# A change to a kernel

A Trainium2 kernel in Tile. Each change is traced through the code before it is run; then its result is given, and at the end why.

## The inputs

From the reference program:

~~~python
D_MODEL = 1024
BATCH = 1
SEQ = 128
DEPTH = 2
DEC_BATCH = 1
DEC_SEQ = 256
PAST_LEN = 128
GRID_W = 64
N_HEADS = 8
QK_NOPE = 64
QK_ROPE = 32
V_HEAD = 64
Q_LORA = 384
KV_LORA = 256
AXIS_ROPE = QK_ROPE // 2
ROPE_THETA = 10000.0
Q_BLOCK = 128
W_CONF = D_MODEL // 4
CONF_K = 31
W_SC = D_MODEL // 4
SC_K = 3
W_FN = D_MODEL // 4
FN_GROUPS = 4
FN_GROUP_W = W_FN // FN_GROUPS
N_BRANCH = 4
FF_HIDDEN = ((8 * D_MODEL // 3 + 255) // 256) * 256
EPS = 1e-6
OFF_QA = 0
OFF_KVA = OFF_QA + Q_LORA
OFF_CONF = OFF_KVA + KV_LORA + QK_ROPE
OFF_SC = OFF_CONF + 2 * W_CONF
OFF_FN = OFF_SC + 3 * W_SC
OFF_GATE = OFF_FN + W_FN
IN_COLS = OFF_GATE + N_BRANCH * D_MODEL
kernel_name = 'hybrid_mla_conv_fourier_diffusion_step'
_drawn_inputs = setup_inputs
def setup_inputs(seed: int = 0) -> dict:
    key = jax.random.key(seed)
    ks = iter(jax.random.split(key, 40))
    def nrm(shape, scale):
        return jax.random.normal(next(ks), shape, jnp.float32) * scale
    def gain(shape):
        return 1.0 + nrm(shape, 0.02)
    d = D_MODEL
    return {
        'x_prompt': nrm((BATCH, SEQ, d), 1.0),
        'x_sample': nrm((DEC_BATCH, DEC_SEQ, d), 1.0),
        'cache_ckv': nrm((DEC_BATCH, DEPTH, PAST_LEN, KV_LORA), 1.0),
        'cache_krope': nrm((DEC_BATCH, DEPTH, PAST_LEN, QK_ROPE), 1.0),
        'c': nrm((DEC_BATCH, d), 1.0),
        'c_ctx': nrm((d,), 1.0),
        'w_ada': nrm((DEPTH, d, 6 * d), 0.5 * d ** -0.5),
        'b_ada': nrm((DEPTH, 6 * d), 0.01),
        'g_norm1': gain((DEPTH, d)),
        'g_norm2': gain((DEPTH, d)),
        'w_in': nrm((DEPTH, d, IN_COLS), d ** -0.5),
        'g_qa': gain((DEPTH, Q_LORA)),
        'w_qb': nrm((DEPTH, Q_LORA, N_HEADS * (QK_NOPE + QK_ROPE)), Q_LORA ** -0.5),
        'g_kva': gain((DEPTH, KV_LORA)),
        'w_kvb': nrm((DEPTH, KV_LORA, N_HEADS * (QK_NOPE + V_HEAD)), KV_LORA ** -0.5),
        'w_o_mla': nrm((DEPTH, N_HEADS * V_HEAD, d), (N_HEADS * V_HEAD) ** -0.5),
        'w_conf_dw': nrm((DEPTH, CONF_K, W_CONF), CONF_K ** -0.5),
        'b_conf_dw': nrm((DEPTH, W_CONF), 0.01),
        'g_conf_ln': gain((DEPTH, W_CONF)),
        'b_conf_ln': nrm((DEPTH, W_CONF), 0.01),
        'w_conf_pw': nrm((DEPTH, W_CONF, d), W_CONF ** -0.5),
        'w_sc_conv': nrm((DEPTH, SC_K, W_SC), SC_K ** -0.5),
        'w_sc_out': nrm((DEPTH, W_SC, d), W_SC ** -0.5),
        'w_fn': nrm((DEPTH, W_FN, d), W_FN ** -0.5),
        'w_out': nrm((DEPTH, d, d), d ** -0.5),
        'w_ffn_gate': nrm((DEPTH, d, FF_HIDDEN), d ** -0.5),
        'w_ffn_up': nrm((DEPTH, d, FF_HIDDEN), d ** -0.5),
        'w_ffn_down': nrm((DEPTH, FF_HIDDEN, d), FF_HIDDEN ** -0.5),
        'g_final': gain((d,)),
    }
def setup_inputs(seed=0):
    import zlib
    import numpy as np
    out = dict(_drawn_inputs(seed))
    spreads = {}
    factors = {'cache_ckv': 5.12,
     'cache_krope': 8.0,
     'b_ada': 3.076,
     'g_norm1': 2.845,
     'g_norm2': 6.742,
     'g_qa': 8.0,
     'g_kva': 7.691,
     'b_conf_dw': 23.988,
     'g_conf_ln': 53.297,
     'b_conf_ln': 182.823,
     'g_final': 20.052}
    for name, (base, spread) in spreads.items():
        noise = np.random.default_rng([zlib.crc32(name.encode()), seed]).standard_normal(out[name].shape)
        drawn = base * np.exp(spread * noise) if base else spread * noise
        out[name] = __import__('jax').numpy.asarray(drawn.astype(out[name].dtype))
    for name, factor in factors.items():
        out[name] = (out[name] * factor).astype(out[name].dtype)
    return out
~~~

## The kernel

This version passes the check below. Parts that the changes do not touch are left out, as marked.

~~~python
from collections import deque
from contextlib import ExitStack
import numpy as np
import concourse.bass as bass
import concourse.tile as tile
from concourse import mybir
from concourse._compat import with_exitstack
from concourse.masks import make_identity
F32 = mybir.dt.float32
F32R = mybir.dt.float32r
AF = mybir.ActivationFunctionType
ALU = mybir.AluOpType
AX = mybir.AxisListType
D = 1024
DEPTH = 2
TP = 128
TS = 256
TT = TP + TS
NH = 8
FF = 2816
EPS = 1e-6
THIRDS = ((0, 7), (7, 14), (14, 22))
ADA_GAP = 2
PE_MODS = ((0, 2), (0, 4), (0, 3), (0, 5), (1, 5))
ROW_MODS = ((1, 1), (1, 0), (1, 2), (1, 4), (1, 3))
ROW_RATE = 0.78
FIRST_PREP = ("p1 w p2", "s0 s1 p3", "w s2 s3", "p4 w s4 p5 s5", "s6 s7 p6 w", "p7 w")
FIRST_ADA = (2, 1, 2, 2, 0, 0)
N_RAW = 7
N_SPLIT = 3
AHEAD = 2
GATE_BUDGET = 1.8
BRANCHES = ((3, "w_fn", 2, 1), (2, "w_sc_out", 2, 0), (0, "w_o_mla", 4, 5), (1, "w_conf_pw", 2, 3))
N_R = 30
N_F = 24
PP = slice(0, TP)
SS = slice(TP, TT)
def _rope_perm():
    d = np.arange(32)
    return np.where(d % 16 < 8, d + 8, d - 8)
def _first_cols():
    raw = 640 + np.arange(32)
    tiles = [t * 128 + np.arange(128) for t in range(5)]
    return tiles + [np.concatenate([raw, raw, raw, raw[_rope_perm()]])]
def _layer_blocks(l):
    ar = np.arange(128)
    out = []
    def win(c0):
        return c0 + ar
    def tile8(tag, w, cols):
        for k in range(8):
            out.append((tag, w, l, k, cols))
    def k_outer(tag, tiles):
        for k in range(6):
            for w, cols in tiles:
                out.append((tag, w, l, k, cols))
        for w, cols in tiles:
            for k in (6, 7):
                out.append((tag, w, l, k, cols))
    k_outer("ko", [("w_in", cols) for cols in _first_cols()])
    for t in (2, 3, 0, 1):
        tile8("conf", "w_in", win(672 + t * 128))
    for t in (2, 4, 0, 3, 5, 1):
        tile8("sc", "w_in", win(1184 + t * 128))
    for t in range(2):
        tile8("fn", "w_in", win(1952 + t * 128))
    for h in range(NH):
        rope = h * 96 + 64 + np.arange(32)
# ... lines 69 to 79 left out
    for br, w, nk, lag in BRANCHES:
        for o in range(8 + lag):
            if o < 8:
                tile8("gate", "w_in", win(2208 + br * D + o * 128))
            if o >= lag:
                for k in range(nk):
                    out.append(("y", w, l, k, win((o - lag) * 128)))
    for o in range(8):
        tile8("wo", "w_out", win(o * 128))
    k_outer("ko", [(w, win(t * 128)) for t in range(3) for w in ("w_ffn_gate", "w_ffn_up")])
    for a, b in THIRDS:
        for t in range(max(a, 3), b):
# ... lines 92 to 101 left out
    bias = deque(("b", k) for k in range(8))
# ... lines 103 to 127 left out
class _Slots:
    def __init__(self, pool, n, shape, dt, name):
        self.free = deque(pool.tile(shape, dt, name=f"{name}{i}") for i in range(n))
    def get(self):
        return self.free.popleft()
    def put(self, *ts):
        self.free.extend(ts)
class _Stream:
    def __init__(self, nc, ws, plan, raw_p, split_p, on_ada, before_chunk, mid_chunk):
        self.nc, self.ws, self.items = nc, ws, plan
        self.raw_p, self.split_p = raw_p, split_p
# ... lines 139 to 144 left out
        self.raw = {}
        self.halves = {}
        self.cur = None
        self.b = 8
        self.extra = {}
        self.issued = {}
        self.mid_done = True
    def _first_unread(self):
        i = self.pos
        limit = self.mains[self.n_split] if self.n_split < len(self.mains) else len(self.items)
        while i < len(self.items) and self.items[i][0] == "m" and i < limit:
            i += 1
        return i
    def load(self):
        top = min(self._first_unread() + N_RAW, len(self.items))
        while self.n_dma < top:
            i = self.n_dma
            n = 768 if self.items[i][0] == "b" else 1024
            t = self.raw_p.tile([128, 1024], F32, name="raw")
            for c in ((0, 512), (512, 1024)) if i == self.mains[0] else ((0, n),):
                self.nc.sync.dma_start(out=t[:, c[0]:c[1]], in_=self.ws[i][:, c[0]:c[1]])
            self.raw[i] = t
            self.issued[i] = self.m
            self.n_dma += 1
            if i in self.extra:
                self.extra.pop(i)()
    def _hi(self):
        i = self.mains[self.n_split]
        self.load()
        r = self.raw[i]
        hi = self.split_p.tile([128, 1024], F32R, name="whi")
        self.nc.scalar.copy(hi, r)
        self.halves[i] = [hi]
    def _split(self):
        i = self.mains[self.n_split]
        if i not in self.halves:
            self._hi()
        hi, r = self.halves[i][0], self.raw.pop(i)
        lo = self.split_p.tile([128, 1024], F32R, name="wlo")
        self.nc.vector.tensor_tensor(out=lo, in0=r, in1=hi.bitcast(F32), op=ALU.subtract)
        self.halves[i].append(lo)
        self.n_split += 1
    def split_next(self):
        self.load()
        self._split()
    def split_first(self):
        r = self.raw.pop(self.mains[0])
        hi, lo = (self.split_p.tile([128, 1024], F32R, name=n) for n in ("whi", "wlo"))
        self.halves[self.mains[0]] = [hi, lo]
        self.n_split = 1
        for n in (slice(0, 512), slice(512, 1024)):
            self.nc.scalar.copy(hi[:, n], r[:, n])
            yield
            self.nc.vector.tensor_tensor(out=lo[:, n], in0=r[:, n], in1=hi[:, n].bitcast(F32), op=ALU.subtract)
            yield
    def used(self):
        if self.b >= 4 and not self.mid_done:
            self.mid_done = True
            self.mid_chunk()
        if self.b < 8 or self.m < 7 or self.n_split == len(self.mains):
            return
        i = self.mains[self.n_split]
        self.load()
        if i in self.raw and self.issued[i] < self.m - 1 and i not in self.halves and self.n_split < self.m + AHEAD + 1:
            self._hi()
    def adas(self, most=99):
        while most and self.pos < len(self.items) and self.items[self.pos][0] != "m":
            most -= 1
            self.load()
            self.on_ada(self.items[self.pos], self.raw.pop(self.pos))
            self.pos += 1
    def chunk(self):
        if not self.mid_done:
            self.mid_chunk()
        self.mid_done = False
# ... lines 220 to 232 left out
        self.b = 0
    def block(self, tag, width=1):
        if self.b == 8:
            self.chunk()
        b = self.b
        assert self.blocks[b][0] == tag, (self.blocks[b][:4], tag)
        self.b += width
        return tuple(t[:, b * 128:(b + width) * 128] for t in self.cur)
class _Tasks:
    def __init__(self):
        self.q = deque()
        self.turn = 0
        self.last = 0
    def add(self, fn, cost=1.0, delay=1, name=None):
        self.q.append((fn, cost, delay, name))
    def first(self, fn, cost=1.0):
        self.q.appendleft((fn, cost, 0, None))
    def run(self, budget):
        self.turn += 1
        fresh = True
        while self.q and self.turn >= self.last + self.q[0][2] and (fresh or self.q[0][1] <= budget):
            fn, cost, _, _ = self.q.popleft()
            fn()
            budget -= cost
            fresh = False
            self.last = self.turn
        return budget
    def until(self, name):
        while any(t[3] == name for t in self.q):
            self.q.popleft()[0]()
        self.last = self.turn
@with_exitstack
def kernel_body(ctx: ExitStack, tc: tile.TileContext, ws, xin, vec, cv, cc, kr, tab_d, dft_d,
                            out_x, out_ckv, out_kr):
    nc = tc.nc
    plan = _plan()
    V0 = _vec_layout()
    const = ctx.enter_context(tc.tile_pool(name="const", bufs=1))
    raw_p = ctx.enter_context(tc.tile_pool(name="raw_p", bufs=N_RAW))
    split_p = ctx.enter_context(tc.tile_pool(name="split_p", bufs=N_SPLIT))
    act_p = ctx.enter_context(tc.tile_pool(name="act_p", bufs=1))
    soft_p = ctx.enter_context(tc.tile_pool(name="soft_p", bufs=2))
    small = ctx.enter_context(tc.tile_pool(name="small", bufs=8))
    tr_p = ctx.enter_context(tc.tile_pool(name="tr_p", bufs=1))
    rt_p = ctx.enter_context(tc.tile_pool(name="rt_p", bufs=1))
    ps_acc = ctx.enter_context(tc.tile_pool(name="ps_acc", bufs=3, space=bass.MemoryType.PSUM))
    ps_s = ctx.enter_context(tc.tile_pool(name="ps_s", bufs=2, space=bass.MemoryType.PSUM))
    ps_t = ctx.enter_context(tc.tile_pool(name="ps_t", bufs=2, space=bass.MemoryType.PSUM))
    ps_a = ctx.enter_context(tc.tile_pool(name="ps_a", bufs=1, space=bass.MemoryType.PSUM))
    F = _Slots(act_p, N_F, [128, 400], F32, "f")
    R = _Slots(act_p, N_R, [128, 386], F32R, "r")
    x = const.tile([128, 8, TT], F32, name="x")
    vecs = const.tile([128, vec.shape[1]], F32, name="vecs")
    tab = const.tile([128, TS], F32, name="tab")
    dft = const.tile([128, 1536], F32, name="dft")
    ident = const.tile([128, 128], F32, name="ident")
    ones = {n: const.tile([128, 128], F32, name=f"ones{n}") for n in (1024, 384, 256)}
    eps = const.tile([128, 1], F32, name="eps")
    silu_c = const.tile([128, 8, 32], F32, name="silu_c")
    c_tmp = const.tile([128, 2, 8, 2], F32, name="c_tmp")
    mod = const.tile([128, DEPTH, 6, 8, 2], F32, name="mod")
    bias0 = const.tile([128, 6, 2], F32, name="bias0")
    gqa_s = const.tile([128, DEPTH, 3], F32, name="gqa_s")
    dw_h = const.tile([128, DEPTH, 2, 31], F32, name="dw_h")
    ln_h = const.tile([128, 2, DEPTH, 2], F32, name="ln_h")
    kT = const.tile([128, NH, 512], F32, name="kT")
    v_sb = const.tile([128, 4, 512], F32, name="v_sb")
    c_row = kT[:, 0:4, :].rearrange("p a b -> p (a b)")
    junk = v_sb.rearrange("p a b -> p (a b)")
    cpad = [const.tile([128, 429], F32, name=f"cpad{i}") for i in range(2)]
    spad = [const.tile([128, 387], F32, name=f"spad{i}") for i in range(2)]
    def vv(name, *shape):
        o, n = V0[name]
        a = vecs[:, o:o + n]
        if len(shape) == 2:
            return a.rearrange("p (a b) -> p a b", a=shape[0])
        if len(shape) == 3:
            return a.rearrange("p (a b c) -> p a b c", a=shape[0], b=shape[1])
        return a
    b_ada = vv("b_ada", DEPTH, 6, 8)
    g_norm = {1: vv("g_norm1", DEPTH, 8), 2: vv("g_norm2", DEPTH, 8)}
    g_qa = vv("g_qa", DEPTH, 3)
    g_kva = vv("g_kva", DEPTH, 2)
    w_dw = vv("w_conf_dw", DEPTH, 2, 31)
    b_dw = vv("b_conf_dw", DEPTH, 2)
    g_ln = vv("g_conf_ln", DEPTH, 2)
    b_ln = vv("b_conf_ln", DEPTH, 2)
    w_sc = vv("w_sc_conv", DEPTH, 2, 3)
    g_fin = vv("g_final")
    c_in = vv("c", 8, 2)
    dve, act, pe, pool = nc.vector, nc.scalar, nc.tensor, nc.gpsimd
    AT = slice(0, TT)
    HALVES = ((PP, 0), (SS, 1))
    def mm(out, lhsT, rhs, start=True, stop=True):
        pe.matmul(out, lhsT=lhsT, rhs=rhs, start=start, stop=stop)
    def mm3(out, w, m, start, stop, n=AT):
        mm(out, w[0], m[0][:, n], start, False)
        mm(out, w[0], m[1][:, n], False, False)
        mm(out, w[1], m[0][:, n], False, stop)
    def tt(out, a, b, op):
        dve.tensor_tensor(out=out, in0=a, in1=b, op=op)
    def ts(out, a, s, op):
        dve.tensor_scalar(out=out, in0=a, scalar1=s, scalar2=None, op0=op)
    def stt(out, a, s, b, op0, op1):
        dve.scalar_tensor_tensor(out=out, in0=a, scalar=s, in1=b, op0=op0, op1=op1)
    def actf(out, a, func, **k):
        act.activation(out=out, in_=a, func=func, **k)
    def tables(name):
        act.preload_act_table_set(name)
    def new_acc():
        return ps_acc.tile([128, 512], F32, name="acc")
    def new_s():
        return ps_s.tile([128, 512], F32, name="sps")
    def new_t():
        return ps_t.tile([128, 512], F32, name="tps")
    def sub_hi(src, hi, lo, n=AT):
        tt(lo[:, n], src, hi[:, n].bitcast(F32), ALU.subtract)
    def split(src, n=AT):
        hi, lo = R.get(), R.get()
        act.copy(hi[:, n], src)
        sub_hi(src, hi, lo, n)
        return hi, lo
    held = []
    def hold(*fns):
        old, held[:] = list(held), fns
        for fn in old:
            fn()
    def split_hi(src, n=AT):
        hi, lo = R.get(), R.get()
        act.copy(hi[:, n], src)
        return (hi, lo), lambda: sub_hi(src, hi, lo, n)
# ... lines 364 to 367 left out
    sh_pad = [None]
    def on_ada(item, raw):
# ... lines 370 to 373 left out
        if k == 0:
            ada_ps[0] = ps_a.tile([128, 512], F32, name="adaps")
        ps = ada_ps[0]
# ... lines 377 to 392 left out
    def c_rows():
        nc.sync.dma_start(out=c_row, in_=cv[:, :].rearrange("r d -> (r d)").partition_broadcast(128))
    def c_rows_tanh():
        actf(junk, c_row, AF.Tanh, scale=0.5)
    def c_rows_silu(r):
        z = c_row[:, r * D:(r + 1) * D]
        stt(z, junk[:, r * D:(r + 1) * D], 1.0, z, ALU.add, ALU.mult)
    def on_row(item, raw):
        _, l, p, t = item
        for r in range(2):
            dve.scalar_tensor_tensor(out=junk[:, 0:D], in0=raw, scalar=0.5, in1=c_row[:, r * D:(r + 1) * D],
                                     op0=ALU.mult, op1=ALU.mult, accum_out=mod[:, l, p, t, r:r + 1])
        if t == 7:
            m = mod[:, l, p]
            tt(m, m, b_ada[:, l, p, :, None].to_broadcast([128, 8, 2]), ALU.add)
            mod_end(l, p, m)
    def mod_end(l, p, m, t=slice(0, 8)):
        if p in (1, 4):
            g = g_norm[1 if p == 1 else 2][:, l, t, None].to_broadcast([128, t.stop - t.start, 2])
            stt(m, m, 1.0, g, ALU.add, ALU.mult)
        elif p == 2:
            ts(m, m, 0.5, ALU.mult)
    def ada_end(item, ps):
        tr = tr_p.tile([128, 256], F32, name="tr")
        if item[0] == "b":
            dve.transpose(out=tr[:, 0:192], in_=ps[:, 0:192])
            dve.tensor_copy(bias0, tr[:, 0:192].rearrange("p (t c) -> p t c", c=32)[:, :, 0:2])
            return
        if item[0] == "h":
            t = slice(4 * item[1], 4 * item[1] + 4)
            dve.transpose(out=tr[:, 0:128], in_=ps[:, 0:128])
            m = mod[:, 0, 1, t]
            tt(m, tr[:, 0:128].rearrange("p (t c) -> p t c", c=32)[:, :, 0:2],
               b_ada[:, 0, 1, t, None].to_broadcast([128, 4, 2]), ALU.add)
            mod_end(0, 1, m, t)
            return
        _, l, p, _ = item
        dve.transpose(out=tr, in_=ps[:, 0:256])
        m = mod[:, l, p]
        tt(m, tr.rearrange("p (t c) -> p t c", c=32)[:, :, 0:2],
           b_ada[:, l, p, :, None].to_broadcast([128, 8, 2]), ALU.add)
        mod_end(l, p, m)
        if p == 0 and l == 0:
            t = F.get()
            sh_pad[0] = t
            dve.memset(t[:, 0:256], 0.0)
            dve.tensor_copy(t[:, 0:256].rearrange("p (k c) -> p k c", c=32)[:, :, 0:2], m)
    def before_chunk():
        urgent.run(9.0)
        for fn in attn_at.get((attn_slot[0], "pe"), ()):
            fn()
    def mid_chunk():
        for fn in attn_at.get((attn_slot[0], "use"), ()):
            fn()
        attn_slot[0] += 1
        slow.run(max(tasks.run(budget[0]), 0.0))
    st = _Stream(nc, ws, plan, raw_p, split_p, on_ada, before_chunk, mid_chunk)
    def proj(tag, hs, out):
        n = len(hs)
        for k in range(n):
            mm3(out, st.block(tag), hs[k], k == 0, k == n - 1)
            st.used()
    def add_sq(src, acc):
        sq = F.get()
        actf(sq[:, AT], src, AF.Square)
        if acc is None:
            return sq
        tt(acc[:, AT], acc[:, AT], sq[:, AT], ALU.add)
        F.put(sq)
        return acc
    def rstd_a(acc, n, ps, start=True):
        mm(ps[:, AT], ones[n], acc[:, AT], start)
        F.put(acc)
        y, a = F.get(), F.get()
        actf(a[:, AT], ps[:, AT], AF.Ln, bias=eps[:, 0:1])
        actf(y[:, AT], a[:, AT], AF.Exp, scale=-0.5)
        return y, a, ps
    def rstd_b(s):
        y, a, ps = s
        tt(a[:, AT], y[:, AT], y[:, AT], ALU.mult)
        stt(a[:, AT], ps[:, AT], EPS, a[:, AT], ALU.add, ALU.mult)
        dve.tensor_scalar(out=a[:, AT], in0=a[:, AT], scalar1=-0.5, scalar2=1.5, op0=ALU.mult, op1=ALU.add)
        tt(y[:, AT], y[:, AT], a[:, AT], ALU.mult)
        F.put(a)
        return y
    norm = {}
    tail_ps = new_t()
    def mods(l, which):
        return (mod[:, l, 1], mod[:, l, 0]) if which == 1 else (mod[:, l, 4], mod[:, l, 3])
    def scale_x(o, src, dst, A):
        for n, j in HALVES:
            ts(dst[:, n], src[:, n], A[:, o, j:j + 1], ALU.mult)
    def x_done(o, l, which):
        xv = x[:, o, :]
        if o == 0:
            tables("natural_log_exp_and_others")
        if which is None:
            xa = F.get()
            ts(xa[:, AT], xv, g_fin[:, o:o + 1], ALU.mult)
            norm["xa", o] = xa
            if o == 7:
                mm(tail_ps[:, AT], ones[1024], norm["ss"][:, AT], True, False)
                norm["ss"] = None
            norm["ss"] = add_sq(xv, norm.get("ss"))
            return
        A, B = mods(l, which)
        xa = F.get()
        scale_x(o, xv, xa, A)
        (hi, lo), low = split_hi(xa[:, AT])
        pool.tensor_copy(hi[:, TT:TT + 2], B[:, o, :])
        pool.tensor_tensor(out=lo[:, TT:TT + 2], in0=B[:, o, :], in1=hi[:, TT:TT + 2].bitcast(F32),
                           op=ALU.subtract)
        norm["xa", o] = xa
        norm["xs", o] = (hi, lo)
        sq = F.get()
        actf(sq[:, AT], xv, AF.Square)
        def add():
            if o == 0:
                norm["ss"] = sq
            else:
                tt(norm["ss"][:, AT], norm["ss"][:, AT], sq[:, AT], ALU.add)
                F.put(sq)
        hold(low, add)
        if o == 7:
            hold()
    def make_h(k, B):
        t = norm.pop(("xa", k))
        hi, lo = R.get(), R.get()
        for n, j in HALVES:
            actf(hi[:, n], t[:, n], AF.Identity, bias=B[:, k, j:j + 1])
            stt(lo[:, n], t[:, n], B[:, k, j:j + 1], hi[:, n].bitcast(F32), ALU.add, ALU.subtract)
        F.put(t)
        return hi, lo
    def k_outer(l, which, evac, plain=False):
        ps = [new_acc() for _ in range(3)] + [new_s() for _ in range(2)] + [new_t()]
        w2 = AT if plain else slice(0, TT + 2)
        B = mods(l, which)[1]
        h = []
        rstd = None
        def finish(i):
            t = norm["xa", i]
            tt(t[:, AT], t[:, AT], rstd[:, AT], ALU.mult)
        for k in range(6):
            for t in range(6):
                mm3(ps[t][:, w2], st.block("ko"), norm["xs", k], k == 0, False, w2)
                st.used()
                if plain and t == 0:
                    first_prep(k)
            R.put(*norm.pop(("xs", k)))
            if plain and k == 2:
                st.adas()
                urgent.run(9.0)
            if k == (4 if plain else 0):
                state = rstd_a(norm.pop("ss"), 1024, new_t())
            elif k == (5 if plain else 1):
                rstd = rstd_b(state)
            elif k == 2 and not plain:
                for i in range(8):
                    finish(i)
            elif k > 2 and not plain:
                h += [make_h(len(h) + i, B) for i in range(2)]
        for t in range(6):
            for k in (6, 7):
                mm3(ps[t][:, w2], st.block("ko"), norm["xs", k], False, k == 7, w2)
                st.used()
            evac(t, ps[t], rstd)
            if plain:
                st.adas(FIRST_ADA[t])
                if t == 0:
                    for i in range(8):
                        finish(i)
                elif t == 3:
                    urgent.run(9.0)
                    h += [make_h(i, B) for i in range(8)]
                elif t == 4:
                    st.split_next()
            if t < 2 and not plain:
                h += [make_h(len(h) + i, B) for i in range(1)]
        for k in (6, 7):
            R.put(*norm.pop(("xs", k)))
        F.put(rstd)
        return h
    def bias_of(ps):
        b = small.tile([128, 2], F32, name="bias")
        dve.tensor_copy(b, ps[:, TT:TT + 2])
        return b
    ctx_in = {}
    def load_ctx(l):
        nc.sync.dma_start(out=kT[64:96, :, TP:2 * TP], in_=kr[l][:, None, :].to_broadcast([32, NH, TP]))
        ctx_in[l] = F.get()
        nc.sync.dma_start(out=ctx_in[l][:, 0:256], in_=cc[l])
    def start():
        act.dma_start(out=vecs, in_=vec)
        def load_x(a, b):
            for k in range(a, b):
                nc.sync.dma_start(out=x[:, k, :], in_=xin[:, k, :])
        def consts():
            load_ctx(0)
            nc.sync.dma_start(out=tab[64:128, :], in_=tab_d)
            nc.sync.dma_start(out=dft, in_=dft_d)
        for i, a, b in ((3, 0, 1), (4, 1, 2), (5, 2, 4), (10, 4, 5), (11, 5, 8)):
            st.extra[i] = lambda a=a, b=b: load_x(a, b)
        st.extra[30] = consts
        st.load()
        dve.memset(silu_c, 0.0)
        dve.memset(eps, EPS)
        for n, t in ones.items():
            dve.memset(t, 1.0 / n)
        make_identity(nc, ident)
        for t in cpad + spad:
            pool.memset(t, 0.0)
        z, th = c_tmp[:, 0], c_tmp[:, 1]
        ts(z, c_in, 0.5, ALU.mult)
        actf(th, z, AF.Tanh)
        stt(silu_c[:, :, 0:2], th, 1.0, z, ALU.add, ALU.mult)
        tables("natural_log_exp_and_others")
        ts(gqa_s, g_qa, float(96.0 ** -0.5), ALU.mult)
        ts(dw_h, w_dw, 0.5, ALU.mult)
        ts(ln_h[:, 0], g_ln, 0.5, ALU.mult)
        ts(ln_h[:, 1], b_ln, 0.5, ALU.mult)
        st.adas()
        st.load()
        w = st.split_first()
        next(w)
        urgent.run(9.0)
        t = F.get()
        scale_x(0, x[:, 0, :], t, mod[:, 0, 1])
        norm["xs", 0] = split(t[:, AT])
        norm["xa", 0] = t
        for _ in w:
            pass
    def first_prep(k):
        for fn in FIRST_PREP[k].split():
            if fn == "w":
                st.split_next()
            else:
                (prep if fn[0] == "p" else square)(int(fn[1]))
    def prep(o):
        t = F.get()
        for n, j in HALVES:
            actf(t[:, n], x[:, o, n], AF.Copy, scale=mod[:, 0, 1, o, j:j + 1])
        norm["xs", o] = split(t[:, AT])
        norm["xa", o] = t
    def square(o):
        sq = F.get()
        actf(sq[:, AT], x[:, o, :], AF.Square)
        if o == 0:
            norm["ss"] = sq
        else:
            acc = norm["ss"]
            pool.tensor_tensor(out=acc[:, AT], in0=acc[:, AT], in1=sq[:, AT], op=ALU.add)
            F.put(sq)
    def mixers(l):
        if l:
            load_ctx(l)
        lat = {}
        lat_b = [bias0[:, t] for t in range(6)] if l == 0 else []
        def add_bias(t, b):
            for n, j in HALVES:
                actf(lat[t][:, n], lat[t][:, n], AF.Identity, bias=b[:, j:j + 1])
        def evac_first(t, ps, rstd):
            u = F.get()
            lat[t] = u
            tt(u[:, AT], ps[:, AT], rstd[:, AT], ALU.mult)
            if l:
                lat_b.append(bias_of(ps))
        h = k_outer(l, 1, evac_first, plain=l == 0)
        nrm = {}
        qn, ckv_s, ckv_pc = [], [], []
        def lat_bias():
            for t in range(6):
                add_bias(t, lat_b[t])
        def lat_sq():
            for key, ks in (("q", (0, 1, 2)), ("c", (3, 4))):
                for k in ks:
                    nrm[key] = add_sq(lat[k][:, AT], nrm.get(key))
        def lat_rstd_a():
            tables("natural_log_exp_and_others")
            nrm["q"] = rstd_a(nrm["q"], 384, new_t())
            nrm["c"] = rstd_a(nrm["c"], 256, new_t())
        def lat_rstd_b():
            for key in "qc":
                nrm[key] = rstd_b(nrm[key])
# ... lines 676 to 696 left out
        def lat_lo():
            for k in range(3):
                sub_hi(lat[k][:, AT], *qn[k])
            for k in range(2):
                u = lat[3 + k]
                sub_hi(u[:, SS], *ckv_s[k], slice(0, TS))
                sub_hi(u[:, PP], *ckv_pc[k], slice(0, TP))
                sub_hi(ctx_in[l][:, k * TP:(k + 1) * TP], *ckv_pc[k], slice(TP, 2 * TP))
            F.put(ctx_in[l], *(lat[k] for k in range(5)))
        def key_rope():
            u = lat[5]
            act.copy(kT[64:96, 0, PP], u[64:96, PP])
            rt = rt_p.tile([128, TS], F32, name="rt")
            tt(rt[64:96, :], u[96:128, SS], tab[96:128, :], ALU.mult)
            tt(kT[64:96, 0, 256:512], u[64:96, SS], tab[64:96, :], ALU.mult)
            tt(kT[64:96, 0, 256:512], kT[64:96, 0, 256:512], rt[64:96, :], ALU.add)
            F.put(u)
            pool.dma_start(out=out_kr[l], in_=kT[64:96, 0, PP])
        def key_rope_all():
            act.copy(kT[64:96, 1:NH, PP], kT[64:96, 0:1, PP].to_broadcast([32, NH - 1, TP]))
            act.copy(kT[64:96, 1:NH, 256:512], kT[64:96, 0:1, 256:512].to_broadcast([32, NH - 1, TS]))
        def lat_tasks():
            tasks.add(lat_bias, 0.0)
            tasks.add(lat_sq, 1.5, 0)
            tasks.add(key_rope, 1.1, 1)
            tasks.add(lat_rstd_a, 0.0, 1)
            tasks.add(lat_rstd_b, 3.3)
            tasks.add(lat_scale, 2.4, 0)
            tasks.add(lat_lo, 2.8)
            tasks.add(key_rope_all, 0.0, 1, "lat")
        if l:
            lat_tasks()
        th = []
        tables("exp_and_others")
        for i in range(2):
            ps = new_acc()
            proj("conf", h, ps[:, AT])
            t = F.get()
            actf(t[:, AT], ps[:, AT], AF.Tanh, scale=0.5)
            th.append(t)
        co = []
        for i in range(2):
            ps = new_acc()
            proj("conf", h, ps[:, AT])
            stt(cpad[i][:, 15:143], th[i][:, PP], 1.0, ps[:, PP], ALU.add, ALU.mult)
            stt(cpad[i][:, 158:414], th[i][:, SS], 1.0, ps[:, SS], ALU.add, ALU.mult)
            F.put(th[i])
        def tap(i, j):
            if j == 0:
                co.append(F.get())
            o = co[i]
            if j == 0:
                dve.tensor_scalar(out=o[:, 0:399], in0=cpad[i][:, 0:399], scalar1=dw_h[:, l, i, 0:1],
                                  scalar2=b_dw[:, l, i:i + 1], op0=ALU.mult, op1=ALU.add)
            else:
                stt(o[:, 0:399], cpad[i][:, j:j + 399], dw_h[:, l, i, j:j + 1], o[:, 0:399],
                    ALU.mult, ALU.add)
        if l == 0:
# ... lines 755 to 758 left out
        for i in range(2):
            ps = new_acc()
            proj("sc", h, ps[:, AT])
            g = F.get()
            act.copy(g[:, AT], ps[:, AT])
# ... lines 764 to 771 left out
        def sc_conv(i):
            s = F.get()
            ts(s[:, 0:385], spad[i][:, 0:385], w_sc[:, l, i, 0:1], ALU.mult)
            for j in (1, 2):
                stt(s[:, 0:385], spad[i][:, j:j + 385], w_sc[:, l, i, j:j + 1], s[:, 0:385],
                    ALU.mult, ALU.add)
            g = gb[i]
            tt(g[:, PP], g[:, PP], s[:, 0:128], ALU.mult)
            tt(g[:, SS], g[:, SS], s[:, 129:385], ALU.mult)
            F.put(s)
        def sc_split(i):
            c_in2.append(split(gb[i][:, AT]))
            F.put(gb[i])
# ... lines 785 to 819 left out
        def four3():
            t = F.get()
            act.copy(t[:, AT], four["ps"][:, AT])
            d_f.append(t)
        def d_split(i):
            d_in.append(split(d_f[i][:, AT]))
            F.put(d_f[i])
# ... lines 827 to 837 left out
        def ln_mean():
            ln["ps"] = ps = new_acc()
            for n, c in ((PP, 0), (SS, 143)):
                for i in range(2):
                    mm(ps[:, n], ones[256], co[i][:, c:c + n.stop - n.start], i == 0, i == 1)
        def ln_center():
            ps = ln["ps"]
            for i in range(2):
                z = F.get()
                tt(z[:, PP], co[i][:, 0:128], ps[:, PP], ALU.subtract)
                tt(z[:, SS], co[i][:, 143:399], ps[:, SS], ALU.subtract)
                F.put(co[i])
                ln[i] = z
        def ln_sq():
            for i in range(2):
                ln["ss"] = add_sq(ln[i][:, AT], ln.get("ss"))
        def ln_rstd_a():
            tables("natural_log_exp_and_others")
            ln["r"] = rstd_a(ln["ss"], 256, new_acc())
            tables("exp_and_others")
# ... lines 858 to 869 left out
        def ln_silu():
            for i in range(2):
                z, t = ln[i], ln["t", i]
                stt(z[:, AT], t[:, AT], 1.0, z[:, AT], ALU.add, ALU.mult)
                F.put(t)
                b_in.append(split(z[:, AT]))
                F.put(z)
# ... lines 877 to 879 left out
        for hd in range(NH):
# ... lines 881 to 885 left out
            rt = rt_p.tile([128, TS], F32, name="rt")
# ... lines 887 to 903 left out
        def scores(hd):
            q = qT[hd]
            ps = [new_s() for _ in range(2)]
            for b in range(2):
                mm(ps[b][:, AT], q[0:96, 128 + 128 * b:256 + 128 * b], kT[0:96, hd, 128:512])
            mm(ps[0][:, TT:512], q[0:96, PP], kT[0:96, hd, PP])
            heads[hd] = ps
        def parts(ps):
            return ((ps[0][:, AT], 0, 384), (ps[1][:, AT], 384, 768), (ps[0][:, TT:512], 768, 896))
        def exps(hd):
            ps = heads[hd]
            mx = small.tile([128, 3], F32, name="mx")
            sm = small.tile([128, 3], F32, name="sm")
            for j, (s, _, _) in enumerate(parts(ps)):
                dve.tensor_reduce(out=mx[:, j:j + 1], in_=s, axis=AX.X, op=ALU.max, negate=True)
            p = soft_p.tile([128, 896], F32, name="p")
            for j, (s, a, b) in enumerate(parts(ps)):
                actf(p[:, a:b], s, AF.Exp, bias=mx[:, j:j + 1], accum_out=sm[:, j:j + 1])
            heads[hd] = (p, sm, ps)
        def shares(hd):
            p, sm, ps = heads[hd]
            dve.reciprocal(out=sm, in_=sm)
            for j, (_, a, b) in enumerate(parts(ps)):
                actf(p[:, a:b], p[:, a:b], AF.Copy, scale=sm[:, j:j + 1])
            heads[hd] = [p, None, None]
        def turn(hd):
            p = heads[hd][0]
            ps = [new_t() for _ in range(2)]
            for j in range(2):
                cols = (256, 640, 768) if j else (0, 384, 128, 512)
                for i, c in enumerate(cols):
                    pe.transpose(ps[j][:, i * 128:(i + 1) * 128], p[:, c:c + 128], ident)
            heads[hd][2] = ps
        def turned(hd):
            pT = soft_p.tile([128, 896], F32, name="pT")
            for j in range(2):
                n = 384 if j else 512
                act.copy(pT[:, 512 * j:512 * j + n], heads[hd][2][j][:, 0:n])
            heads[hd][1] = pT
# ... lines 943 to 955 left out
        def valued(pr):
            o_in[pr] = split(o_in[pr][:, AT])
            F.put(qT[2 * pr], qT[2 * pr + 1])
        attn_at.clear()
        attn_slot[0] = 0
        def at(slot, kind, fn, *a):
            attn_at.setdefault((slot, kind), []).append(lambda: fn(*a))
# ... lines 963 to 1000 left out
        def gate():
            ps = new_acc()
            proj("gate", h, ps[:, AT])
            t = F.get()
            actf(t[:, AT], ps[:, AT], AF.Tanh, scale=0.5)
            return t
        merged = []
        for (br, _, _, lag), name, src in zip(BRANCHES, "dcab", (d_in, c_in2, o_in, b_in)):
# ... lines 1009 to 1053 left out
    def x_update(o, ps, g):
        for n, j in HALVES:
            stt(x[:, o, n], ps[:, n], g[:, o, j:j + 1], x[:, o, n], ALU.mult, ALU.add)
    def ffn(l):
        hid = {}
        first = {}
        def evac_gu(t, ps, rstd):
            b = bias_of(ps)
            u = F.get()
            tt(u[:, AT], ps[:, AT], rstd[:, AT], ALU.mult)
            first[t] = (u, b)
            if t % 2 == 0:
                for n, j in HALVES:
                    actf(u[:, n], u[:, n], AF.Silu, bias=b[:, j:j + 1])
        def first_mul(i):
            s, (u, b) = first[2 * i][0], first[2 * i + 1]
            for n, j in HALVES:
                stt(u[:, n], u[:, n], b[:, j:j + 1], s[:, n], ALU.add, ALU.mult)
            F.put(s)
        def first_split(i):
            u = first[2 * i + 1][0]
            hid[i] = split(u[:, AT])
            F.put(u)
        h = k_outer(l, 2, evac_gu)
        budget[0] = 2.0
        for i in range(3):
            tasks.add(lambda i=i: first_mul(i), 0.7)
            tasks.add(lambda i=i: first_split(i), 0.5, 0, "hid")
        for n_third, (a, b) in enumerate(THIRDS):
            for t in range(max(a, 3), b):
                ps = new_acc()
                proj("gu", h, ps[:, AT])
                s = F.get()
                actf(s[:, AT], ps[:, AT], AF.Silu)
                ps = new_acc()
                proj("gu", h, ps[:, AT])
                tt(s[:, AT], s[:, AT], ps[:, AT], ALU.mult)
                if t == 21:
                    for r in h:
                        R.put(*r)
                hid[t], low = split_hi(s[:, AT])
                hold(low, lambda s=s: F.put(s))
            tasks.until("hid")
            hold()
            for o in range(8):
                ps = new_acc()
                for k in range(a, b):
                    mm3(ps[:, AT], st.block("dn"), hid[k], k == a, k == b - 1)
                    st.used()
                if o == 7:
                    for k in range(a, b):
                        R.put(*hid.pop(k))
                x_update(o, ps, mod[:, l, 5])
                if n_third == 2:
                    x_done(o, l + 1, 1 if l + 1 < DEPTH else None)
    with tc.manual_schedule():
        start()
        for l in range(DEPTH):
            mixers(l)
            ffn(l)
        rstd = rstd_b(rstd_a(norm.pop("ss"), 1024, tail_ps, False))
        for o in range(8):
            xa = norm["xa", o]
            tt(xa[:, AT], xa[:, AT], rstd[:, AT], ALU.mult)
            (nc.sync if o % 2 else nc.scalar).dma_start(out=out_x[:, o, :], in_=xa[:, AT])
def _vec_layout():
    sizes = [("c", 16), ("b_ada", DEPTH * 48), ("g_norm1", DEPTH * 8), ("g_norm2", DEPTH * 8),
             ("g_qa", DEPTH * 3), ("g_kva", DEPTH * 2), ("w_conf_dw", DEPTH * 62), ("b_conf_dw", DEPTH * 2),
             ("g_conf_ln", DEPTH * 2), ("b_conf_ln", DEPTH * 2), ("w_sc_conv", DEPTH * 6), ("g_final", 8)]
    out, o = {}, 0
    for n, s in sizes:
        out[n] = (o, s)
        o += s
    return out
def _tables():
    inv = (np.float32(10000.0) ** (-np.arange(0, 16, 2, dtype=np.float32) / np.float32(16))).astype(np.float32)
    pos = np.arange(TS)
    d = np.arange(32)
    p = np.where(d[:, None] < 16, pos[None] // 64, pos[None] % 64).astype(np.float32)
    ang = (p * inv[d % 8][:, None]).astype(np.float32)
    sign = np.where(d % 16 < 8, -1.0, 1.0)[:, None]
    tab = np.concatenate([np.cos(ang), sign * np.sin(ang)]).astype(np.float32)
    def cs(n):
        i = np.arange(n)
        a = 2 * np.pi * ((i[:, None] * i[None]) % n) / n
        return np.cos(a) / np.sqrt(n), np.sin(a) / np.sqrt(n)
    c64, s64 = (np.kron(np.eye(2), m) for m in cs(64))
# ... lines 1141 to 1166 left out
    def feat(m):
        m = m.reshape(m.shape[:-1] + (m.shape[-1] // 128, 128))
        return np.moveaxis(m, -1, 0)
# ... lines 1170 to 1184 left out
_OUTS = [(128, 8, TT), (DEPTH, 128, 2, TP), (DEPTH, 32, TP)]
def kernel(**inputs):
# ... lines 1187 to 1191 left out
    for name, a in _layout(inputs).items():
        arrays[f"in_{name}"] = a
        args.append(nc.dram_tensor(f"in_{name}", a.shape, mybir.dt.from_np(a.dtype), kind="ExternalInput").ap())
    for i, shape in enumerate(_OUTS):
        args.append(nc.dram_tensor(f"out_{i}", shape, F32, kind="ExternalOutput").ap())
# ... lines 1197 to 1205 left out
~~~

## The check

Each version is built for the chip and then run in the instruction-level simulator with its race detector on. The run must end, and the outputs must be finite and agree with the reference within bounds. A version can fail by a data race, a semaphore race, a deadlock, NaN or inf, wrong values, a read of memory that it has not written, or a refusal by the build. The simulator fills memory that was never written with NaN and refuses most reads of bytes that still belong to an earlier tile. Tile gives a tile its slot at its first write; tiles of one tag take their slots in the order in which the code first writes them, while other ready work may be reordered; a deadlock over slots is found when the kernel is built. The race detector takes semaphore waits and drains, with what follows from them, as order. Queue order serves between TensorE's matmuls and transposes, except in the row-tile case below; on another engine it does not order a compute instruction's write after an earlier compute instruction's read, whatever the distance. It also counts as data races, when nothing orders them, two engines on one PSUM bank and 32-partition quadrant, reads included; two matmuls from different row tiles of one tiling mode into one bank and quadrant; and two Pool instructions in which different Q7 cores both read or both write the same 16 partitions, the cores being counted from each operand's start partition. A wait on an engine's compute instruction covers its earlier compute instructions. Most reads of SBUF or PSUM bytes last written under another tensor's name are refused, padding included.

## Change 1, to the kernel above

~~~diff
--- before.py
+++ after.py
@@ -24,8 +24,8 @@
 PE_MODS = ((0, 2), (0, 4), (0, 3), (0, 5), (1, 5))
 ROW_MODS = ((1, 1), (1, 0), (1, 2), (1, 4), (1, 3))
 ROW_RATE = 0.78
-FIRST_PREP = ("p1 w p2", "s0 s1 p3", "w s2 s3", "p4 w s4 p5 s5", "s6 s7 p6 w", "p7 w")
-FIRST_ADA = (2, 1, 2, 2, 0, 0)
+FIRST_PREP = ("p1 w p2", "s0 s1 p3", "w s2 s3 s4", "p4 s5 p5 s6 s7", "w p6", "p7")
+FIRST_ADA = ((4, 1), (5, 2), (5, 4), (6, 0), (6, 2), (6, 2), (6, 3), (6, 3))
 N_RAW = 7
 N_SPLIT = 3
 AHEAD = 2
@@ -58,7 +58,10 @@
             for k in (6, 7):
                 out.append((tag, w, l, k, cols))
     k_outer("ko", [("w_in", cols) for cols in _first_cols()])
-    for t in (2, 3, 0, 1):
+    for k in range(8):
+        for t in (2, 3):
+            out.append(("conf", "w_in", l, k, win(672 + t * 128)))
+    for t in (0, 1):
         tile8("conf", "w_in", win(672 + t * 128))
     for t in (2, 4, 0, 3, 5, 1):
         tile8("sc", "w_in", win(1184 + t * 128))
@@ -163,11 +166,11 @@
             t = self.raw_p.tile([128, 1024], F32, name="raw")
             for c in ((0, 512), (512, 1024)) if i == self.mains[0] else ((0, n),):
                 self.nc.sync.dma_start(out=t[:, c[0]:c[1]], in_=self.ws[i][:, c[0]:c[1]])
+                if i in self.extra:
+                    self.extra.pop(i)()
             self.raw[i] = t
             self.issued[i] = self.m
             self.n_dma += 1
-            if i in self.extra:
-                self.extra.pop(i)()
     def _hi(self):
         i = self.mains[self.n_split]
         self.load()
@@ -175,18 +178,19 @@
         hi = self.split_p.tile([128, 1024], F32R, name="whi")
         self.nc.scalar.copy(hi, r)
         self.halves[i] = [hi]
-    def _split(self):
+    def _split(self, parts=1):
         i = self.mains[self.n_split]
         if i not in self.halves:
             self._hi()
         hi, r = self.halves[i][0], self.raw.pop(i)
         lo = self.split_p.tile([128, 1024], F32R, name="wlo")
-        self.nc.vector.tensor_tensor(out=lo, in0=r, in1=hi.bitcast(F32), op=ALU.subtract)
+        for n in (slice(i * 1024 // parts, (i + 1) * 1024 // parts) for i in range(parts)):
+            self.nc.vector.tensor_tensor(out=lo[:, n], in0=r[:, n], in1=hi[:, n].bitcast(F32), op=ALU.subtract)
         self.halves[i].append(lo)
         self.n_split += 1
-    def split_next(self):
+    def split_next(self, parts=1):
         self.load()
-        self._split()
+        self._split(parts)
     def split_first(self):
         r = self.raw.pop(self.mains[0])
         hi, lo = (self.split_p.tile([128, 1024], F32R, name=n) for n in ("whi", "wlo"))
@@ -287,7 +291,7 @@
     dft = const.tile([128, 1536], F32, name="dft")
     ident = const.tile([128, 128], F32, name="ident")
     ones = {n: const.tile([128, 128], F32, name=f"ones{n}") for n in (1024, 384, 256)}
-    eps = const.tile([128, 1], F32, name="eps")
+    eps, eps_h = (const.tile([128, 1], F32, name=n) for n in ("eps", "eps_h"))
     silu_c = const.tile([128, 8, 32], F32, name="silu_c")
     c_tmp = const.tile([128, 2, 8, 2], F32, name="c_tmp")
     mod = const.tile([128, DEPTH, 6, 8, 2], F32, name="mod")
@@ -432,11 +436,11 @@
         tt(m, tr.rearrange("p (t c) -> p t c", c=32)[:, :, 0:2],
            b_ada[:, l, p, :, None].to_broadcast([128, 8, 2]), ALU.add)
         mod_end(l, p, m)
-        if p == 0 and l == 0:
-            t = F.get()
-            sh_pad[0] = t
-            dve.memset(t[:, 0:256], 0.0)
-            dve.tensor_copy(t[:, 0:256].rearrange("p (k c) -> p k c", c=32)[:, :, 0:2], m)
+    def pad_shift(m):
+        t = F.get()
+        sh_pad[0] = t
+        pool.memset(t[:, 0:256], 0.0)
+        pool.tensor_copy(t[:, 0:256].rearrange("p (k c) -> p k c", c=32)[:, :, 0:2], m)
     def before_chunk():
         urgent.run(9.0)
         for fn in attn_at.get((attn_slot[0], "pe"), ()):
@@ -476,7 +480,7 @@
         F.put(a)
         return y
     norm = {}
-    tail_ps = new_t()
+    tail = []
     def mods(l, which):
         return (mod[:, l, 1], mod[:, l, 0]) if which == 1 else (mod[:, l, 4], mod[:, l, 3])
     def scale_x(o, src, dst, A):
@@ -487,13 +491,8 @@
         if o == 0:
             tables("natural_log_exp_and_others")
         if which is None:
-            xa = F.get()
-            ts(xa[:, AT], xv, g_fin[:, o:o + 1], ALU.mult)
-            norm["xa", o] = xa
-            if o == 7:
-                mm(tail_ps[:, AT], ones[1024], norm["ss"][:, AT], True, False)
-                norm["ss"] = None
             norm["ss"] = add_sq(xv, norm.get("ss"))
+            ts(xv, xv, g_fin[:, o:o + 1], ALU.mult)
             return
         A, B = mods(l, which)
         xa = F.get()
@@ -531,22 +530,41 @@
         rstd = None
         def finish(i):
             t = norm["xa", i]
-            tt(t[:, AT], t[:, AT], rstd[:, AT], ALU.mult)
+            eng = pool if plain and i > 4 else dve
+            eng.tensor_tensor(out=t[:, AT], in0=t[:, AT], in1=rstd[:, AT], op=ALU.mult)
+        w0 = []
+        def first_products(t, ps, m):
+            w0.append(st.block("ko"))
+            mm(ps[t][:, AT], w0[t][0], m[0][:, AT], True, False)
+            if t == 5:
+                for i in range(6):
+                    mm(ps[i][:, AT], w0[i][0], m[1][:, AT], False, False)
+                for i in range(6):
+                    mm(ps[i][:, AT], w0[i][1], m[0][:, AT], False, False)
         for k in range(6):
             for t in range(6):
-                mm3(ps[t][:, w2], st.block("ko"), norm["xs", k], k == 0, False, w2)
+                if plain and k == 0:
+                    first_products(t, ps, norm["xs", 0])
+                else:
+                    mm3(ps[t][:, w2], st.block("ko"), norm["xs", k], k == 0, False, w2)
                 st.used()
                 if plain and t == 0:
                     first_prep(k)
+                if plain and (k, t) == (5, 1):
+                    rstd = rstd_b(rstd_a(norm.pop("ss"), 1024, new_t()))
+                    st.split_next()
+                if plain and (k, t) in FIRST_ADA:
+                    st.adas(1)
             R.put(*norm.pop(("xs", k)))
             if plain and k == 2:
                 st.adas()
                 urgent.run(9.0)
-            if k == (4 if plain else 0):
+                st.split_next()
+            if k == 0 and not plain:
                 state = rstd_a(norm.pop("ss"), 1024, new_t())
-            elif k == (5 if plain else 1):
+            elif k == 1 and not plain:
                 rstd = rstd_b(state)
-            elif k == 2 and not plain:
+            elif k == (5 if plain else 2):
                 for i in range(8):
                     finish(i)
             elif k > 2 and not plain:
@@ -555,17 +573,21 @@
             for k in (6, 7):
                 mm3(ps[t][:, w2], st.block("ko"), norm["xs", k], False, k == 7, w2)
                 st.used()
-            evac(t, ps[t], rstd)
+            if not plain or t < 4:
+                evac(t, ps[t], rstd)
             if plain:
-                st.adas(FIRST_ADA[t])
-                if t == 0:
-                    for i in range(8):
-                        finish(i)
-                elif t == 3:
+                for _ in range(FIRST_ADA.count((6, t))):
+                    st.adas(1)
+                if t == 3:
                     urgent.run(9.0)
-                    h += [make_h(i, B) for i in range(8)]
-                elif t == 4:
+                    st.split_next(2)
+                    h += [make_h(i, B) for i in range(4)]
+                    pad_shift(B)
+                elif t == 5:
                     st.split_next()
+                    h += [make_h(i, B) for i in range(4, 8)]
+                    evac(4, ps[4], rstd)
+                    evac(5, ps[5], rstd)
             if t < 2 and not plain:
                 h += [make_h(len(h) + i, B) for i in range(1)]
         for k in (6, 7):
@@ -590,12 +612,13 @@
             load_ctx(0)
             nc.sync.dma_start(out=tab[64:128, :], in_=tab_d)
             nc.sync.dma_start(out=dft, in_=dft_d)
-        for i, a, b in ((3, 0, 1), (4, 1, 2), (5, 2, 4), (10, 4, 5), (11, 5, 8)):
+        for i, a, b in ((4, 0, 2), (5, 2, 4), (8, 4, 5), (11, 5, 8)):
             st.extra[i] = lambda a=a, b=b: load_x(a, b)
         st.extra[30] = consts
         st.load()
         dve.memset(silu_c, 0.0)
         dve.memset(eps, EPS)
+        dve.memset(eps_h, -0.5 * EPS)
         for n, t in ones.items():
             dve.memset(t, 1.0 / n)
         make_identity(nc, ident)
@@ -610,14 +633,22 @@
         ts(dw_h, w_dw, 0.5, ALU.mult)
         ts(ln_h[:, 0], g_ln, 0.5, ALU.mult)
         ts(ln_h[:, 1], b_ln, 0.5, ALU.mult)
-        st.adas()
+        warm_ps = new_t()
+        warm(warm_ps, 8)
+        for _ in range(4):
+            st.adas(1)
+        warm(warm_ps, 4)
         st.load()
         w = st.split_first()
         next(w)
         urgent.run(9.0)
         t = F.get()
         scale_x(0, x[:, 0, :], t, mod[:, 0, 1])
-        norm["xs", 0] = split(t[:, AT])
+        hi, lo = R.get(), R.get()
+        for n, j in HALVES:
+            actf(hi[:, n], x[:, 0, n], AF.Copy, scale=mod[:, 0, 1, 0, j:j + 1])
+        sub_hi(t[:, AT], hi, lo)
+        norm["xs", 0] = hi, lo
         norm["xa", 0] = t
         for _ in w:
             pass
@@ -627,6 +658,9 @@
                 st.split_next()
             else:
                 (prep if fn[0] == "p" else square)(int(fn[1]))
+    def warm(ps, n):
+        for _ in range(n):
+            mm(ps[:, 0:128], ones[1024], ones[1024])
     def prep(o):
         t = F.get()
         for n, j in HALVES:
@@ -728,9 +762,12 @@
             lat_tasks()
         th = []
         tables("exp_and_others")
-        for i in range(2):
-            ps = new_acc()
-            proj("conf", h, ps[:, AT])
+        pair = [new_acc() for _ in range(2)]
+        for k in range(8):
+            for ps in pair:
+                mm3(ps[:, AT], st.block("conf"), h[k], k == 0, k == 7)
+                st.used()
+        for ps in pair:
             t = F.get()
             actf(t[:, AT], ps[:, AT], AF.Tanh, scale=0.5)
             th.append(t)
@@ -1100,22 +1137,53 @@
                 for k in range(a, b):
                     mm3(ps[:, AT], st.block("dn"), hid[k], k == a, k == b - 1)
                     st.used()
+                    if l + 1 == DEPTH and (o, k) == (7, FF // 128 - 4):
+                        for n, j in HALVES:
+                            tail.append(new_s())
+                            mm(tail[j][:, n], ones[1024], norm["ss"][:, n], True, False)
                 if o == 7:
                     for k in range(a, b):
                         R.put(*hid.pop(k))
+                if n_third == 2 and l + 1 == DEPTH and o == 7:
+                    return last_tile(ps, mod[:, l, 5])
                 x_update(o, ps, mod[:, l, 5])
                 if n_third == 2:
                     x_done(o, l + 1, 1 if l + 1 < DEPTH else None)
+    def last_tile(ps, g):
+        sq, y, v = F.get(), F.get(), F.get()
+        for n, j in HALVES:
+            stt(x[:, 7, n], ps[:, n], g[:, 7, j:j + 1], x[:, 7, n], ALU.mult, ALU.add)
+            actf(sq[:, n], x[:, 7, n], AF.Square)
+            mm(tail[j][:, n], ones[1024], sq[:, n], False, True)
+        ts(x[:, 7, :], x[:, 7, :], g_fin[:, 7:8], ALU.mult)
+        for n, j in HALVES:
+            actf(y[:, n], tail[j][:, n], AF.Ln, bias=eps[:, 0:1])
+            if j == 0:
+                dve.tensor_scalar(out=v[:, n], in0=tail[j][:, n], scalar1=EPS, scalar2=-0.5, op0=ALU.add,
+                                  op1=ALU.mult)
+            actf(y[:, n], y[:, n], AF.Exp, scale=-0.5)
+        actf(v[:, SS], tail[1][:, SS], AF.Identity, scale=-0.5, bias=eps_h[:, 0:1])
+        def newton(n):
+            tt(sq[:, n], y[:, n], y[:, n], ALU.mult)
+            tt(v[:, n], v[:, n], sq[:, n], ALU.mult)
+            stt(y[:, n], v[:, n], 1.5, y[:, n], ALU.add, ALU.mult)
+        def write(eng, queue, a, b, n):
+            xa = x[:, a:b, n]
+            eng.tensor_tensor(out=xa, in0=xa, in1=y[:, None, n].to_broadcast(list(xa.shape)), op=ALU.mult)
+            queue.dma_start(out=out_x[:, a:b, n], in_=xa)
+        newton(PP)
+        write(dve, nc.sync, 0, 4, PP)
+        write(pool, nc.scalar, 4, 8, PP)
+        newton(SS)
+        write(dve, nc.sync, 0, 2, SS)
+        write(pool, nc.scalar, 6, 8, SS)
+        write(dve, nc.sync, 2, 4, SS)
+        write(dve, nc.scalar, 4, 6, SS)
     with tc.manual_schedule():
         start()
         for l in range(DEPTH):
             mixers(l)
             ffn(l)
-        rstd = rstd_b(rstd_a(norm.pop("ss"), 1024, tail_ps, False))
-        for o in range(8):
-            xa = norm["xa", o]
-            tt(xa[:, AT], xa[:, AT], rstd[:, AT], ALU.mult)
-            (nc.sync if o % 2 else nc.scalar).dma_start(out=out_x[:, o, :], in_=xa[:, AT])
 def _vec_layout():
     sizes = [("c", 16), ("b_ada", DEPTH * 48), ("g_norm1", DEPTH * 8), ("g_norm2", DEPTH * 8),
              ("g_qa", DEPTH * 3), ("g_kva", DEPTH * 2), ("w_conf_dw", DEPTH * 62), ("b_conf_dw", DEPTH * 2),
~~~

### Trace

1. Diff in order:
 - FIRST_PREP and FIRST_ADA re-time weight splits, squares and modulation items.
 - `_layer_blocks`: conf tiles 2 and 3 become k-major.
 - `load`: extras fire inside the DMA-piece loop.
 - `_split(parts)`: `lo` may be written in pieces.
 - `eps_h`: new [128,1] constant.
 - `pad_shift` leaves `ada_end` and moves to Pool.
 - `tail_ps` becomes the list `tail`, two "sps" banks.
 - `x_done(None)` scales x in place.
 - `k_outer`: `first_products`, Pool in `finish`, rstd at (5,1), evacs of 4 and 5 delayed.
 - `start`: extras at 4, 5, 8, 11; warm matmuls in a "tps" bank; `hi` taken from x.
 - conf pair loop; new `last_tile`; old epilogue removed.

2. Split slots. Block number is 6k+t; chunk c is blocks 8c to 8c+7. Splits come as follows: 1 at block 0, 2 at block 12, 3 after block 17, 4 at block 24, 5 at block 31, 6 after block 43, 7 after block 47. Chunks start at 8, 16, 24, 32, 40, 48, so each split is ready. At block 24 `st.block` opens chunk 3 before `first_prep(4)`. With three slots, split n takes the slot of chunk n-3: split 3 needs chunk 0 (ended at 7), split 5 chunk 2 (23), split 6 chunk 3 (31), split 7 chunk 4 (39). All those matmuls are issued earlier, so no slot cycle arises.

3. Could the generator's `i` in `_split` clobber the outer `i`? A generator expression has its own scope, so `self.halves[i].append(lo)` uses the item index. With parts=2 the slices are 0:512 and 512:1024; `lo` is fully written.

4. Ada order; `_plan` and `chunk` are left out. The old budget of 2, 1 before chunk 5 and 2, 2 after it, and the new one of (4,1), then three before block 40, then four after it, agree with eight items for (l,p)=(0,0), one before main 4. `adas` stops at an "m" in any case. The unseen split cannot be settled further. `start` calls `adas(1)` four times instead of `adas()`; this fits four leading "h" items, since tile 0 needs only `mod` tiles 0-3, and `p4` first needs the second half, after `st.adas()` and `urgent.run` at k==2.

5. Is `sh_pad` set before a "b" item reads it? `urgent.run(9.0)` at t==3 forms mod (0,0), then `pad_shift(B)` writes all 256 columns: memset zero, then the two columns of each 32. Between them `split_next(2)` and `make_h` call no `adas`. The shape of B, [128,8,2], matches the strided output. The read in `on_ada` is unseen, but the setting point is still the t==3 stage.

6. x loads. After the first split pos is at main 0, and the unread index is at least 5, so `load` has reached item 11 by the first `split_next`. x tiles 4 to 7 are therefore requested before s4 at k=2 and s5 to s7 at k=3. x0 and x1 come with item 4, inside the first `load` of seven items. If item 4 is `mains[0]`, the extra pops after the first half and the second trip finds it gone. Every x read follows its DMA in the code.

7. `first_products`. Six blocks, 0 to 5, lie in one chunk, so the retained views in `w0` stay valid. Each of six banks gets start=True once, then hi·lo and lo·hi without start. The Trainium skill's PSUM page says a first flag clears its own 2 KiB bank only; these are six separate banks. The sum per bank equals `mm3`. k=1 onward continues with start=False.

8. rstd at (5,1). Squares s0 to s7 are all issued by k=3. `new_t` takes the second tps bank beside ps[5]; `warm_ps` was last written in `start`, so its slot is free. `finish` at the end of k=5 needs `xa` 7, made at (5,0). Pool takes i=5, 6, 7 with SBUF operands only, which is legal for it. `make_h` for 0-3 and then 4-7 follows. Evacuations 4 and 5 still come before `pair` and use live `rstd`, which is put last. R peaks no higher than 16 for h plus 4 for xs 6 and 7.

9. Warm matmuls read `ones[1024]` after its memset and write 128 columns, never read. `hi` in `start` is x times the scale on ScalarE, rounded to F32R; `lo` = t − hi with t the same product, so the pair still sums to t.

10. Conf. Plan order is k outer, t in (2,3); the loop takes `st.block("conf")` for pair[0], then pair[1] per k. 16 blocks either way, two acc banks of three. `th` order is unchanged.

11. Space, in bytes per partition with 32-byte padding: raw 28672, split 24576, F 38400, R 47040, x 12288, soft 14336, kT 16384, v_sb 8192, dft 6144, pads 6592, other consts 7872, small 768, tr and rt 2048: 213312? The "other consts" figure was too large: vecs 1184, tab 1024, ident 512, ones 1536, eps 32, silu 1024, c_tmp 128, mod 768, bias0 64, gqa 32, dw_h 512, ln_h 32 make 6848. The total is 212288; `eps_h` makes 212320, below about 212,800.

12. Tail. FF//128−4 = 18, inside (14,22); at o=7 `ss` holds tiles 0 to 6. Each half starts its own sps bank, over columns 0:128 and 128:384. `last_tile` adds tile 7's square with start=False into the same columns, so the bits are set and it accumulates. The sps banks were last used by `k_outer`, long evacuated.

13. Does the in-place gain harm the square? `add_sq` reads xv before `ts(xv, xv, ...)`, and for tile 7 `actf(sq)` precedes `ts`; Tile carries the write-after-read across engines. Ln on ScalarE and `tensor_scalar` on VectorE read one bank, tail[0]; Tile's bank tracking serialises them.

14. Newton. v = −0.5(mean+EPS), on VectorE for PP and by Identity with `eps_h` for SS; v·y²+1.5, times y, matches `rstd_b`. All columns of y, v and sq are written first. The output pieces PP 0:4, 4:8 and SS 0:2, 6:8, 2:4, 4:6 cover out_x once. newton(SS) touches other columns than the PP reads. `y[:, None, n].to_broadcast` gives the shape of xa, as the key-rope broadcast does.

15. Forecast. No fault followed from a printed line. The unseen `_plan` and `chunk` leave some doubt about item order. The riskiest new access is the two-bank `tail` accumulation with two engines reading tail[0]; separate start=True lines per bank and Tile's bank serialisation close it. The version should pass.

Verdict before the run: it passes the check (chance of passing: 84 in 100).

### Result

The version passed the check.

## Why change 1 passed

A near version deadlocked:

~~~text
DeadlockException: Deadlock detected!
Tile tps_495 (needed by I-496, InstMatmult from kernel.py::330) is waiting for a slot of tag 'tps' (without tag= or offset=, a tile's tag is its name) of pool 'ps_t' (bufs=2); all of that tag's slots are held by tps_167, tps_295.
Tile raw_524 (needed by I-525, InstDMACopy from kernel.py::168) is waiting for a slot of tag 'raw' (without tag= or offset=, a tile's tag is its name) of pool 'raw_p' (bufs=7); all of that tag's slots are held by raw_342, raw_397, raw_399, raw_415, raw_425, raw_465, raw_522.
If the tiles on a line above must be live at the same time, raise bufs= for their tag or give some of them another tag.
[cut]
~~~

From that version to this one (the hunks that bear on the fault; 9 others are left out):

~~~diff
--- before.py
+++ after.py
@@ -480,5 +481,5 @@
         return y
     norm = {}
-    tail_ps = new_t()
+    tail = []
     def mods(l, which):
         return (mod[:, l, 1], mod[:, l, 0]) if which == 1 else (mod[:, l, 4], mod[:, l, 3])
@@ -491,11 +492,6 @@
             tables("natural_log_exp_and_others")
         if which is None:
-            xa = F.get()
-            ts(xa[:, AT], xv, g_fin[:, o:o + 1], ALU.mult)
-            norm["xa", o] = xa
-            if o == 7:
-                mm(tail_ps[:, AT], ones[1024], norm["ss"][:, AT], True, False)
-                norm["ss"] = None
             norm["ss"] = add_sq(xv, norm.get("ss"))
+            ts(xv, xv, g_fin[:, o:o + 1], ALU.mult)
             return
         A, B = mods(l, which)
@@ -535,19 +531,35 @@
         def finish(i):
             t = norm["xa", i]
-            tt(t[:, AT], t[:, AT], rstd[:, AT], ALU.mult)
+            eng = pool if plain and i > 4 else dve
+            eng.tensor_tensor(out=t[:, AT], in0=t[:, AT], in1=rstd[:, AT], op=ALU.mult)
+        w0 = []
+        def first_products(t, ps, m):
+            w0.append(st.block("ko"))
+            mm(ps[t][:, AT], w0[t][0], m[0][:, AT], True, False)
+            if t == 5:
+                for i in range(6):
+                    mm(ps[i][:, AT], w0[i][0], m[1][:, AT], False, False)
+                for i in range(6):
+                    mm(ps[i][:, AT], w0[i][1], m[0][:, AT], False, False)
         for k in range(6):
             for t in range(6):
-                mm3(ps[t][:, w2], st.block("ko"), norm["xs", k], k == 0, False, w2)
+                if plain and k == 0:
+                    first_products(t, ps, norm["xs", 0])
+                else:
+                    mm3(ps[t][:, w2], st.block("ko"), norm["xs", k], k == 0, False, w2)
                 st.used()
                 if plain and t == 0:
-                    if k == 5:
-                        rstd = rstd_b(state)
                     first_prep(k)
+                if plain and (k, t) == (5, 1):
+                    rstd = rstd_b(rstd_a(norm.pop("ss"), 1024, new_t()))
+                    st.split_next()
+                if plain and (k, t) in FIRST_ADA:
+                    st.adas(1)
             R.put(*norm.pop(("xs", k)))
             if plain and k == 2:
                 st.adas()
+                urgent.run(9.0)
                 st.split_next()
-                urgent.run(9.0)
-            if k == (4 if plain else 0):
+            if k == 0 and not plain:
                 state = rstd_a(norm.pop("ss"), 1024, new_t())
             elif k == 1 and not plain:
@@ -613,9 +634,9 @@
         ts(ln_h[:, 0], g_ln, 0.5, ALU.mult)
         ts(ln_h[:, 1], b_ln, 0.5, ALU.mult)
-        warm(8)
+        warm_ps = new_t()
+        warm(warm_ps, 8)
         for _ in range(4):
             st.adas(1)
-            warm(2)
-        warm(4)
+        warm(warm_ps, 4)
         st.load()
         w = st.split_first()
@@ -638,7 +659,7 @@
             else:
                 (prep if fn[0] == "p" else square)(int(fn[1]))
-    def warm(n):
+    def warm(ps, n):
         for _ in range(n):
-            mm(tail_ps[:, 0:128], ones[1024], ones[1024])
+            mm(ps[:, 0:128], ones[1024], ones[1024])
     def prep(o):
         t = F.get()
@@ -1117,10 +1138,46 @@
                     mm3(ps[:, AT], st.block("dn"), hid[k], k == a, k == b - 1)
                     st.used()
+                    if l + 1 == DEPTH and (o, k) == (7, FF // 128 - 4):
+                        for n, j in HALVES:
+                            tail.append(new_s())
+                            mm(tail[j][:, n], ones[1024], norm["ss"][:, n], True, False)
                 if o == 7:
                     for k in range(a, b):
                         R.put(*hid.pop(k))
+                if n_third == 2 and l + 1 == DEPTH and o == 7:
+                    return last_tile(ps, mod[:, l, 5])
                 x_update(o, ps, mod[:, l, 5])
                 if n_third == 2:
                     x_done(o, l + 1, 1 if l + 1 < DEPTH else None)
+    def last_tile(ps, g):
+        sq, y, v = F.get(), F.get(), F.get()
+        for n, j in HALVES:
+            stt(x[:, 7, n], ps[:, n], g[:, 7, j:j + 1], x[:, 7, n], ALU.mult, ALU.add)
+            actf(sq[:, n], x[:, 7, n], AF.Square)
+            mm(tail[j][:, n], ones[1024], sq[:, n], False, True)
+        ts(x[:, 7, :], x[:, 7, :], g_fin[:, 7:8], ALU.mult)
+        for n, j in HALVES:
+            actf(y[:, n], tail[j][:, n], AF.Ln, bias=eps[:, 0:1])
+            if j == 0:
+                dve.tensor_scalar(out=v[:, n], in0=tail[j][:, n], scalar1=EPS, scalar2=-0.5, op0=ALU.add,
+                                  op1=ALU.mult)
+            actf(y[:, n], y[:, n], AF.Exp, scale=-0.5)
+        actf(v[:, SS], tail[1][:, SS], AF.Identity, scale=-0.5, bias=eps_h[:, 0:1])
+        def newton(n):
+            tt(sq[:, n], y[:, n], y[:, n], ALU.mult)
+            tt(v[:, n], v[:, n], sq[:, n], ALU.mult)
+            stt(y[:, n], v[:, n], 1.5, y[:, n], ALU.add, ALU.mult)
+        def write(eng, queue, a, b, n):
+            xa = x[:, a:b, n]
+            eng.tensor_tensor(out=xa, in0=xa, in1=y[:, None, n].to_broadcast(list(xa.shape)), op=ALU.mult)
+            queue.dma_start(out=out_x[:, a:b, n], in_=xa)
+        newton(PP)
+        write(dve, nc.sync, 0, 4, PP)
+        write(pool, nc.scalar, 4, 8, PP)
+        newton(SS)
+        write(dve, nc.sync, 0, 2, SS)
+        write(pool, nc.scalar, 6, 8, SS)
+        write(dve, nc.sync, 2, 4, SS)
+        write(dve, nc.scalar, 4, 6, SS)
     with tc.manual_schedule():
         start()
@@ -1128,9 +1185,4 @@
             mixers(l)
             ffn(l)
-        rstd = rstd_b(rstd_a(norm.pop("ss"), 1024, tail_ps, False))
-        for o in range(8):
-            xa = norm["xa", o]
-            tt(xa[:, AT], xa[:, AT], rstd[:, AT], ALU.mult)
-            (nc.sync if o % 2 else nc.scalar).dma_start(out=out_x[:, o, :], in_=xa[:, AT])
 def _vec_layout():
     sizes = [("c", 16), ("b_ada", DEPTH * 48), ("g_norm1", DEPTH * 8), ("g_norm2", DEPTH * 8),
~~~

The easiest break was the two-slot `ps_t` pool. Tile gives a slot at a tile's first write. In `k_outer`, `new_t()` gives `ps[5]` one slot until its evacuation, which needs `rstd`, and `rstd_a(norm.pop("ss"), 1024, new_t())` needs the other.

The near version kept `tail_ps = new_t()` and wrote it early through `mm(tail_ps[:, 0:128], ones[1024], ones[1024])`. Its last use was in the closing `rstd_b(rstd_a(norm.pop("ss"), 1024, tail_ps, False))`, so that slot was held through the whole kernel. The message fits: tps_167 is likely `tail_ps`, tps_295 `ps[5]`, and tps_495 the rstd bank, wanted by a matmul. `ps[5]` cannot be evacuated without `rstd`: a cycle. The raw_524 line is likely a consequence.

Here `warm_ps = new_t()` is last written by `warm(warm_ps, 4)` in `start`, and the tail sum uses `tail.append(new_s())`, written only near the end, after `k_outer` has evacuated its two sps banks. In the passing kernel before the change `tail_ps` existed too, but its first write was in `x_done` at the last tile, so it took no slot earlier. The slot rule is stated in the check and shown by the message.

On a chip. No chip run of this version is shown, and a pass in the simulator leaves that open.

The trace in hindsight. The forecast was right. Step 8 decided it: it counted `ps[5]` plus the rstd bank against two tps slots and closed `warm_ps` by its last write in `start`; step 12 closed the sps banks of `tail`. Step 15 named the `tail` accumulation as the riskiest access, whereas the near version's run points to the tps slot. One figure is false: step 11 gives `vecs` 1184 bytes, but the sizes in `_vec_layout` sum to 310 floats, which is 1240 bytes, or 1248 padded. Step 4 rested on the left-out `_plan` and `chunk`, including its guess of four leading "h" items, and step 5 on the unseen read in `on_ada`; the pass settles the item order for the simulator. With 1248 for `vecs`, the space total of step 11 is 212384 bytes, not 212320; it is still below about 212,800, so the step's conclusion holds.

To carry over. When a change adds an early write, such as warm-up matmuls, to a PSUM tile whose last use is late, count that tag's slots from the first write to the last use against every group that needs them in between.
